# A change to a kernel

A Trainium2 kernel in Tile. Each change is traced through the code before it is run; then its result is given, and at the end why.

## The inputs

From the reference program:

~~~python
D_MODEL = 1024
BATCH = 1
SEQ = 256
DEPTH = 2
D_FF = 2816
EPS = 1e-6
Q_BLOCK = 128
NEG_INF = -1e30
MLA_HEADS = 8
MLA_NOPE_DIM = 64
MLA_ROPE_DIM = 32
MLA_V_DIM = 64
MLA_Q_RANK = 256
MLA_KV_RANK = 128
ROPE_BASE = 10000.0
DIFF_HEADS = 8
DIFF_HEAD_DIM = 32
POOL_WINDOWS = (2, 4, 8, 16)
POOL_GROUP = 128
POOL_WIDTH = POOL_GROUP * len(POOL_WINDOWS)
N_BRANCH = 3
BRANCH_WIDTH = 512
DIFF_QK = DIFF_HEADS * 2 * DIFF_HEAD_DIM
DIFF_V = DIFF_HEADS * 2 * DIFF_HEAD_DIM
GATE_WIDTH = N_BRANCH * D_MODEL
IN_SPLITS = (MLA_Q_RANK, MLA_KV_RANK, MLA_ROPE_DIM, DIFF_QK, DIFF_QK, DIFF_V, POOL_WIDTH, GATE_WIDTH)
IN_WIDTH = sum(IN_SPLITS)
HEAD_DIM = 64
D_PLE = 256
ATTN_Q_HEADS = 8
ATTN_KV_HEADS = 2
ATTN_GROUP = ATTN_Q_HEADS // ATTN_KV_HEADS
WINDOW = 128
ROPE_THETA = 500000.0
ROPE_DIM = HEAD_DIM // 4
MLSTM_HEADS = 4
MLSTM_CHUNK = 64
MLSTM_CONV = 4
GATE_CAP = 15.0
RWKV_HEADS = 4
RWKV_W_RANK = 64
RWKV_A_RANK = 64
RWKV_G_RANK = 128
RWKV_GN_EPS = 64e-5
def setup_inputs(seed=0):
    out = dict(first_inputs(seed))
    for name, value in second_inputs(seed + 1).items():
        if name != "x":
            out[name + "_2"] = value
    return out
def setup_inputs(seed=0):
    import zlib
    import numpy as np
    out = dict(_drawn_inputs(seed))
    spreads = {}
    factors = {'ffn1_norm': 2.886,
     'mla_q_norm': 8.0,
     'mla_kv_norm': 7.595,
     'diff_subln': 3.265,
     'pool_b': 3.71,
     'ffn2_norm': 3.968,
     'attn_sinks_2': 4.088,
     'mlstm_i_bias_2': 64.0,
     'rwkv_k_k_2': 34.408,
     'rwkv_ln_b_2': 8.0,
     'ln_ffn2_post_2': 3.016,
     'ln_ple_pre_2': 4.111}
    for name, (base, spread) in spreads.items():
        noise = np.random.default_rng([zlib.crc32(name.encode()), seed]).standard_normal(out[name].shape)
        drawn = base * np.exp(spread * noise) if base else spread * noise
        out[name] = __import__('jax').numpy.asarray(drawn.astype(out[name].dtype))
    for name, factor in factors.items():
        out[name] = (out[name] * factor).astype(out[name].dtype)
    return out
~~~

## The kernel

This version passes the check below. Parts that the changes do not touch are left out, as marked.

~~~python
import math
from contextlib import ExitStack, contextmanager
import numpy as np
import concourse.bass as bass
from concourse import mybir
F32 = mybir.dt.float32
F32R = mybir.dt.float32r
I32 = mybir.dt.int32
BF16 = mybir.dt.bfloat16
BF16_NP = mybir.dt.np(BF16)
AF = mybir.ActivationFunctionType
ALU = mybir.AluOpType
AX = mybir.AxisListType
PSUM = bass.MemoryType.PSUM
P = 128
T = 256
# ... lines 17 to 23 left out
EPS = 1e-6
# ... lines 25 to 31 left out
def _kchunks(w, nk):
    K, N = w.shape
    a = w.reshape(K // (P * nk), nk, P, N).transpose(0, 2, 1, 3)
    return np.ascontiguousarray(a).reshape(K // (P * nk), P, nk * N)
def _vec_names():
# ... lines 37 to 41 left out
    for l in range(DEPTH):
        out += [(f"b_{n}_{l}", 8) for n in ("f1i", "f1o", "mxi", "mxo", "f2i", "f2o", "pli", "plo", "mu")]
        out += [(f"b_{n}_{l}", 2) for n in ("w0", "a0", "kk", "ka", "rk", "lnw", "lnb", "mn")]
        out += [(f"b_cv_{l}", 16), (f"b_ib_{l}", 1), (f"b_fb_{l}", 1)]
    return out
def _const_names():
    return [("ident", 128), ("ones", 128), ("rot", 128),
            ("rot2", 128), ("icnt", 64), ("m4", 4), ("m2", 2), ("invf1", 1),
            ("invf2", 1)]
def _mask_names():
    return [("cz", 256), ("sw", 256), ("lz", 256), ("bd", 128), ("mk4", 512), ("mx1", 128), ("ms", 640), ("rst", 256)]
# ... lines 53 to 58 left out
def layout(inp):
# ... lines 60 to 111 left out
    for l in range(DEPTH):
        for n, k in (("f1i", "ln_ffn1_pre"), ("f1o", "ln_ffn1_post"), ("mxi", "ln_mix_pre"), ("mxo", "ln_mix_post"),
# ... lines 114 to 116 left out
            v[f"b_{n}_{l}"] = _cols(b[k][l])
# ... lines 118 to 133 left out
    d["vec"] = np.ascontiguousarray(np.concatenate([v[n] for n, _ in _vec_names()], axis=1))
# ... lines 135 to 154 left out
    m["mk4"] = np.concatenate([up * bd, inc * bd, up * bd, inc * bd], axis=1)
    m["mx1"] = ((p[:, None] + 1 == p[None, :]) & (p[:, None] % 2 == 0)).astype(np.float32)
    ms = []
    for z in (2, 4, 8, 16, 32):
        r, q = p[:, None] // z, p[None, :] // z
        ms.append(((r == q + 1) & (q % 2 == 0)).astype(np.float32))
# ... lines 161 to 171 left out
    c["m4"] = (p[:, None] // 32 == np.arange(4)[None]).astype(np.float32)
    c["m2"] = (p[:, None] // 64 == np.arange(2)[None]).astype(np.float32)
# ... lines 174 to 176 left out
    d["cst"] = np.ascontiguousarray(
        np.concatenate([np.asarray(c[n], np.float32) for n, _ in _const_names()], axis=1))
    d["msk"] = np.ascontiguousarray(
        np.concatenate([np.asarray(m[n]) for n, _ in _mask_names()], axis=1).astype(BF16_NP))
    return d
def two(b):
    return b.rearrange("p (a t) -> p a t", a=2)
def four(b):
    return b.rearrange("p (a t) -> p a t", a=4)
def bc(x, n):
    return x.unsqueeze(1).to_broadcast([x.shape[0], n, x.shape[1]])
class Net:
# ... lines 189 to 213 left out
    def phase(s, name, sb, ps):
        s.n += 1
        with s.tc.tile_pool(name=f"{name}_{s.n}", bufs=1, reuse_waits="tile") as a, \
# ... lines 217 to 221 left out
    def tile(s, shape, tag, dt=F32):
        s.n += 1
        pool, bufs = s.tags[tag]
        return pool.tile(shape, dt, tag=tag, name=f"{tag}_{s.n}", bufs=bufs)
    def t2(s, tag, dt=F32):
        return s.tile([P, 2, T], tag, dt)
    def ps(s, tag):
        return s.tile([P, 512], tag)
# ... lines 230 to 232 left out
    def c(s, name, lo=0, hi=None):
        o, w = s.coff[name]
        return s.cst[:, o + lo:o + (w if hi is None else hi)]
    def m(s, name, lo=0, hi=None):
        o, w = s.moff[name]
        return s.msk[:, o + lo:o + (w if hi is None else hi)]
    def fetch(s, out, ap):
        s.tc.keep_in_program_order(s.nc.sync.dma_start(out=out, in_=ap))
    def weights(s, aps, n=CH, parts=4, tags=("wh", "wl")):
# ... lines 242 to 244 left out
        for i in range(np_):
            for ap, n in zip(aps, ns):
                m = n // np_
                raws.append(s.tile([P, 1024], "raw"))
                s.fetch(raws[-1][:, :m], ap[:, i * m:(i + 1) * m])
        out = [Weight(n // parts) for n in ns]
        for i in range(parts):
            for j, w in enumerate(out):
# ... lines 253 to 256 left out
                w.parts.append((hi, lo))
# ... lines 258 to 276 left out
        s.nc.tensor.matmul(bank, lhsT=hi, rhs=a.rearrange("p a t -> p (a t)"), start=start, stop=False, skip_group_check=True)
        s.nc.tensor.matmul(bank[:, :T], lhsT=lo, rhs=a[:, 0], start=False, stop=stop, skip_group_check=True)
    def join(s, out, banks):
        for i, b in enumerate(banks):
            t = s.tile([P, T], "jn")
            s.nc.scalar.activation(t, b[:, T:], AF.Copy)
            s.nc.vector.tensor_tensor(out[:, i], b[:, :T], t, op=ALU.add)
    def gemm2(s, aps, act, tags, ws=None):
        ws = ws or s.weights(aps)
        bs = [[s.ps(t) for t in tags[2 * i:2 * i + 2]] for i in range(len(ws))]
        def tile(k, w, b):
            for j in range(2):
                s.mm2(b[j], w, k * T + j * P, act[k], k == 0, k == 7)
        if len(ws) > 1:
            for k in range(6):
                for w, b in zip(ws, bs):
                    tile(k, w, b)
            for w, b in zip(ws, bs):
                tile(6, w, b)
                tile(7, w, b)
        else:
            for j in range(2):
                for k in range(8):
                    s.mm2(bs[0][j], ws[0], k * T + j * P, act[k], k == 0, k == 7)
        return bs
# ... lines 302 to 306 left out
    def gemm(s, aps, act, tags=("mm", "mm", "mm"), width=256, ws=None, mid=None):
        ws = ws or s.weights(aps, 8 * width)
        bs = [s.ps(t) for _, t in zip(ws, tags)]
        def tile(k, w, b):
            width = w.m * len(w.parts) // 8
            for j in range(-(-width // P)):
                m = min(P, width - j * P)
                s.mm3(b[:m, j * T:(j + 1) * T], w, k * width + j * P, m, act[k], k == 0 and j == 0, k == 7)
        for k in range(6):
            for w, b in zip(ws, bs):
# ... lines 317 to 319 left out
        for w, b in zip(ws, bs):
            tile(6, w, b)
            tile(7, w, b)
        return bs
# ... lines 324 to 347 left out
    def warm(s, tag, n):
        b = s.ps(tag)
        for _ in range(n):
            s.chain(s.nc.tensor.matmul(b[:, :T].rearrange("p (a t) -> p a t", a=2), lhsT=s.zero, rhs=bc(s.zero, 2), start=True, stop=True))
    def spread(s, r, scale=1.0, tag="rb"):
        o = s.tile([P, T], tag)
        s.nc.scalar.activation(o, s.spread_ps(r), AF.Copy, scale=scale)
        return o
    def split(s, hi, lo, src, gain=None, pin=lambda i: i):
        nc = s.nc
        if gain is None:
            pin(nc.scalar.activation(hi, src, AF.Copy))
            pin(nc.vector.tensor_tensor(lo, src, hi.bitcast(F32), op=ALU.subtract))
        else:
            pin(nc.scalar.activation(hi, src, AF.Copy if isinstance(gain, float) else AF.Identity, scale=gain))
# ... lines 363 to 383 left out
        a.s, a.tag, a.per, a.ts = s, tag, per, {}
# ... lines 385 to 400 left out
    def tile(n, k, pin=lambda i: i):
        if n.gain:
            a = n.act[k]
            n.s.split(a[:, 0], a[:, 1], n.s.x[:, k], n.s.v(n.gain, k), pin)
# ... lines 405 to 421 left out
class Final(Norm):
# ... lines 423 to 425 left out
        n.both = s.tile([P, 8], "both")
        s.nc.vector.tensor_tensor(n.both, s.v(fin, 0, 8), s.v(gain, 0, 8), op=ALU.mult)
    def tile(n, k, pin=lambda i: i):
        a = n.act[k]
        n.s.split(a[:, 0], a[:, 1], n.s.x[:, k], n.both[:, k:k + 1], pin)
    def squares(n, b):
# ... lines 432 to 434 left out
        for i in range(2):
            s.nc.scalar.activation(sq[:, i], s.x[:, 2 * b + i], AF.Square, scale=s.v(n.fin, 2 * b + i))
# ... lines 437 to 456 left out
class Post:
# ... lines 458 to 469 left out
    def scale(p, o, bank):
# ... lines 471 to 473 left out
        s.chain(s.nc.scalar.activation(p.yg[o // 2][:, o % 2], bank[:, o % 2], AF.Copy, scale=s.v(p.gain, o)))
    def step(p, o, bank, late=False):
        s = p.s
        nc = s.nc
        if o in (6, 7):
            p.sq[o] = s.tile([P, T], "csum")
            s.chain(nc.scalar.activation(p.sq[o], bank[:, o % 2], AF.Square))
            p.held.append((o, bank))
# ... lines 482 to 485 left out
        if not late and (o < 2 or o in (6, 7)):
            for x in p.held:
                p.scale(*x)
# ... lines 489 to 501 left out
    def finish(p, eps, half, nxt, out=None):
# ... lines 503 to 519 left out
        def mul(k, n):
            y = p.yg[k // 2][:, k % 2:k % 2 + n]
            s.chain(nc.vector.tensor_tensor(y, y, bc(rb, n), op=ALU.mult))
# ... lines 523 to 542 left out
def ffn(s, nrm, wg, wu, wd, evac, ws=None, ahead=None, pre=None, mid=None):
# ... lines 544 to 547 left out
    def down(j, h, last):
        w, = s.weights([wd[j]], tags=("dh", "dl") if last else ("wh", "wl"))
        if last:
            ready.append(ahead and ahead())
        if not acc:
            acc.extend(s.ps("acc") for _ in range(4))
        order = [(kk, o) for o in Post.ORDER for kk in range(2)] if last else [(kk, o) for kk in range(2) for o in range(8)]
        for kk, o in order:
# ... lines 556 to 558 left out
            if last and kk == 1:
                evac(o, two(acc[o // 2]))
# ... lines 561 to 567 left out
    for j in range(NG):
# ... lines 569 to 582 left out
        nc.vector.tensor_tensor(ga, ga, bc(rb, 2), op=ALU.mult)
# ... lines 584 to 600 left out
def ffn_a(s, nrm, l, f, nxt, ws=None, ahead=None, pre=None, mid=None):
    nc, A = s.nc, s.A
    with s.phase("fa", dict(t=2, **FFN_SB), FFN_PS):
        rh = []
        def evac(o, bank):
            if o % 2 == 0:
                return
            if not rh:
                rh.append(s.spread(nrm.r, 0.5))
            t = s.t2("t")
            nc.vector.tensor_tensor(t, bank, bc(rh[0], 2), op=ALU.mult)
# ... lines 612 to 619 left out
    pi_ = s.tile([P, T], "row", I32)
    nc.scalar.dma_start(out=pi_, in_=pos_ap.to_broadcast([P, T]))
    ang, k, r = s.tile([P, T], "row"), s.tile([P, T], "row"), s.tile([P, T], "row")
# ... lines 623 to 641 left out
def distances(s, pos_ap):
    nc = s.nc
    pk, pq = s.tile([P, T], "row", I32), s.tile([P, 2], "posq", I32)
    nc.scalar.dma_start(out=pk, in_=pos_ap.to_broadcast([P, T]))
    nc.scalar.dma_start(out=pq, in_=pos_ap.rearrange("o (h p) -> (o p) h", p=P))
    hk, lk = s.tile([P, T], "row"), s.tile([P, T], "row")
    hq, lq = s.tile([P, 2], "v2"), s.tile([P, 2], "r2")
    for src, hi, lo in ((pk, hk, lk), (pq, hq, lq)):
        sh = s.tile([P, T], "row", I32)[:, :src.shape[1]]
# ... lines 651 to 654 left out
    dm = s.tile([P, 384], "dist")
    for h, o in ((1, slice(0, 256)), (0, slice(256, 384))):
        ks = slice(0, 256) if h else slice(0, 128)
        t = s.tile([P, T], "row")[:, ks]
# ... lines 659 to 661 left out
        nc.vector.scalar_tensor_tensor(dm[:, o], s.m("cz", 0 if h else P, 256), -1e3, t, op0=ALU.mult, op1=ALU.add)
    return dm
SMX = dict(mx=3, sm=3, rs=3)
def softmax_rows(s, sc):
    nc = s.nc
    mx, sm, rs = s.tile([P, 2], "mx"), s.tile([P, 2], "sm"), s.tile([P, 2], "rs")
    nc.vector.tensor_reduce(mx, sc, axis=AX.X, op=ALU.max, negate=True)
    for i in range(2):
        nc.scalar.activation(sc[:, i], sc[:, i], AF.Exp, bias=mx[:, i:i + 1], accum_out=sm[:, i:i + 1])
    nc.vector.reciprocal(rs, sm)
    return rs
def transposed(s, blocks):
# ... lines 674 to 678 left out
    nc.scalar.activation(t, b[:, :len(blocks) * P], AF.Copy)
# ... lines 680 to 685 left out
def mix_a(s, nrm, l, nxt, ws, ahead):
    with s.phase("ma", dict(th=6, y=2, qk=4, cc=4, sc=3, pT=2, qm=2, lam=3, o8=2, **SMX),
                 dict(S=2, PT=2, O=1)):
        return _mix_a(s, nrm, l, nxt, ws, ahead)
def _mix_a(s, nrm, l, nxt, ws, ahead):
# ... lines 691 to 693 left out
    bq, bk, bp = s.gemm(None, act, ("mm", "mm", "S"), ws=ws)
    rb = s.spread(nrm.r)
    r2 = bc(rb, 2)
    cq = s.t2("sc")
    nc.vector.tensor_tensor(cq, two(bq), r2, op=ALU.mult)
    ckv, kr = s.tile([P, T], "row"), s.tile([32, T], "row")
# ... lines 700 to 704 left out
    cka = s.t2("qm", F32R)
    s.split(cka[:, 0], cka[:, 1], ckv, s.v(f"a_kvn_{l}"))
    sq = s.t2("sc")
    nc.scalar.activation(sq, cq, AF.Square)
    sq1 = s.tile([P, T], "row")
    nc.vector.tensor_tensor(sq1, sq[:, 0], sq[:, 1], op=ALU.add)
    rq, _ = s.rstd(s.colsum(sq1), 2, 256 / 96, 96 * EPS)
    sq2 = s.tile([P, T], "row")
    nc.scalar.activation(sq2, ckv, AF.Square)
    rk, _ = s.rstd(s.colsum(sq2), 2, P)
    rkb = s.spread(rk)
    pin = s.tile([P, 4, T], "th")
    for j in range(2):
        b = s.gemm([A["a_win"][l, 7]], act)[0] if j else bp
        nc.vector.tensor_tensor(pin[:, 2 * j:2 * j + 2], two(b), r2, op=ALU.mult)
# ... lines 720 to 722 left out
    for c in range(3):
        b = s.ps("S")
# ... lines 725 to 728 left out
        if c < 2:
            for j in range(2):
                for e in range(2):
                    nc.scalar.activation(qT[4 * c + 2 * j + e][:64], b[e * 64:e * 64 + 64, j * T:(j + 1) * T], AF.Copy)
        else:
            qr = s.t2("sc")
            nc.scalar.activation(qr, two(b), AF.Copy)
            br = s.ps("PT")
            nc.tensor.matmul(br, lhsT=s.c("rot"), rhs=qr.rearrange("p a t -> p (a t)"), start=True, stop=True)
            qs = s.t2("sc")
            nc.vector.tensor_tensor(qs, two(br), bc(sin, 2), op=ALU.mult)
            nc.vector.tensor_tensor(qr, qr, bc(cos, 2), op=ALU.mult)
            nc.vector.tensor_tensor(qr, qr, qs, op=ALU.add)
            for h in range(8):
                nc.scalar.activation(qT[h][64:96], qr[32 * (h % 4):32 * (h % 4) + 32, h // 4], AF.Copy)
    bkr = s.ps("PT")
    nc.tensor.matmul(bkr[:32, :T], lhsT=s.c("rot")[:32, :32], rhs=kr, start=True, stop=True)
    ks = s.tile([32, T], "row")
# ... lines 747 to 749 left out
    for t in (kT.quad(0), kT.quad(1)):
        nc.scalar.activation(t[64:96], bc(kr, 4), AF.Copy)
    wkv, = s.weights([A["a_wukv"][l]], 1024, 2)
    for c in range(2):
        b = s.ps("S")
# ... lines 755 to 762 left out
    for h in range(2):
        b = s.ps("S")
        s.mm3t(b, wkv, 512, 512, cka, h, True, True)
        nc.scalar.activation(vm[:, h], b, AF.Copy, scale=rk[:, h:h + 1])
# ... lines 767 to 769 left out
    pq = Act(s, 4, "th", 2)
    cur = pin
    for st in range(4):
        sh = 1 << st
        dst = aa[st % 2]
        nc.vector.tensor_tensor(dst[:, st:, sh:], cur[:, st:, sh:], cur[:, st:, :T - sh], op=ALU.add)
        nc.vector.tensor_copy(dst[:, st:, :sh], cur[:, st:, :sh])
        m = s.tile([P, T], "row")
        nc.vector.scalar_tensor_tensor(m[:, 16:], dst[:, st, 16:], 0.5 / sh, pin[:, st, 16:], op0=ALU.mult, op1=ALU.subtract)
        nc.vector.tensor_tensor(m[:, :16], dst[:, st, :16], s.c("icnt", 16 * st, 16 * st + 16), op=ALU.mult)
        nc.vector.tensor_tensor(m[:, :16], m[:, :16], pin[:, st, :16], op=ALU.subtract)
        s.split(pq[st][:, 0], pq[st][:, 1], m)
        cur = dst
    for c in range(2):
        b = s.ps("S")
        for j in range(2):
            g = 2 * c + j
            s.mm3(b[:, j * T:(j + 1) * T], wp, g * P, P, pq[g], j == 0, True)
        for j in range(2):
            g = 2 * c + j
            y = s.tile([P, T], "row")
            nc.vector.tensor_scalar(y, b[:, j * T:(j + 1) * T], s.v(f"a_pb_{l}", g), s.v(f"a_ps_{l}", g),
                                    op0=ALU.add, op1=ALU.mult)
            s.split(yp[g][:, 0], yp[g][:, 1], y)
    dqk = Wide(s, 8, "cc")
    vd = []
    def proj(j):
        if j < 4:
            b, = s.gemm([A["a_win"][l, j]], act)
            nc.vector.scalar_tensor_tensor(dqk.pair(j), two(b), 32 ** -0.5 if j < 2 else 1.0, r2, op0=ALU.mult, op1=ALU.mult)
        else:
            if not vd:
                vd.append(s.tile([P, 2, 512], "cc"))
            b = s.gemm_t(A["a_win"][l, j], act)
            for h in range(2):
                nc.scalar.activation(vd[0][:, h, (j - 4) * T:(j - 3) * T], b[:, h * T:(h + 1) * T], AF.Copy,
                                     scale=nrm.r[:, h:h + 1])
    th = Wide(s, 24, "th")
    def gate(i):
        b, = s.gemm([A["a_win"][l, 8 + i]], act)
        g = th.pair(i)
        nc.vector.tensor_tensor(g, two(b), r2, op=ALU.mult)
        nc.scalar.activation(g, g, AF.Tanh, scale=0.5)
    def mla(qt):
        nk = P * (qt + 1)
        ob = s.ps("O")
        for pr in range(4):
            b = s.ps("S")
            for e in range(2):
                nc.tensor.matmul(b[:, e * nk:(e + 1) * nk], lhsT=qT[2 * pr + e][:96, qt * P:(qt + 1) * P],
                                 rhs=kT[2 * pr + e][:96, :nk], start=True, stop=True)
            sc = s.tile([P, 2, nk], "sc")
            nc.vector.scalar_tensor_tensor(sc, two(b[:, :2 * nk]), rq[:, qt:qt + 1], bc(s.m("cz", 0 if qt else P, 256), 2),
                                           op0=ALU.mult, op1=ALU.add)
            rs = softmax_rows(s, sc)
            for e in range(2):
                nc.vector.tensor_scalar(sc[:, e], sc[:, e], rs[:, e:e + 1], None, op0=ALU.mult)
            pt = transposed(s, [sc[:, e, j * P:(j + 1) * P] for e in range(2) for j in range(qt + 1)])
            for e in range(2):
                hd = 2 * pr + e
                for j in range(qt + 1):
                    i = e * (qt + 1) + j
                    nc.tensor.matmul(ob[e * 64:e * 64 + 64, pr * P:(pr + 1) * P], lhsT=vm[:, j, hd * 64:hd * 64 + 64],
                                     rhs=pt[:, i * P:(i + 1) * P], start=j == 0, stop=j == qt, skip_group_check=True)
            if pr == 3:
                ts = slice(qt * P, (qt + 1) * P)
                hi, lo = ym.halves(0, 4)
                s.split(hi[:, :, ts], lo[:, :, ts], four(ob))
            yield
    lv = s.v(f"a_lam_{l}", 0, 4)
    lp, le, nlam = (s.tile([P, 2], "lam") for _ in range(3))
    nc.vector.tensor_tensor(lp[:32], lv[:32, 0:2], lv[:32, 2:4], op=ALU.mult)
    lb = s.ps("st")
    nc.tensor.matmul(lb[:, :2], lhsT=s.c("ones")[:32], rhs=lp[:32], start=True, stop=True)
    nc.scalar.activation(le, lb[:, :2], AF.Exp)
    nc.vector.tensor_tensor(nlam[:, 0:1], le[:, 1:2], le[:, 0:1], op=ALU.subtract)
    nc.vector.tensor_scalar(nlam[:, 0:1], nlam[:, 0:1], lam0, None, op0=ALU.subtract)
    nc.vector.tensor_scalar(nlam[:, 1:2], s.v(f"a_sub_{l}"), 1.0 - lam0, None, op0=ALU.mult)
    def diff(qt):
        nk = P * (qt + 1)
# ... lines 850 to 866 stand in the diff
                nc.vector.scalar_tensor_tensor(sc[:, 0], sc[:, 0], rs[:, 0:1], sc[:, 1], op0=ALU.mult, op1=ALU.add)
                pt = transposed(s, [sc[:, 0, i * P:(i + 1) * P] for i in range(qt + 1)])
                for i in range(qt + 1):
                    nc.tensor.matmul(ob[:, hd * 64:hd * 64 + 64], lhsT=pt[:, i * P:(i + 1) * P],
                                     rhs=vd[0][:, i, hd * 64:hd * 64 + 64], start=i == 0, stop=i == qt, skip_group_check=True)
                if hd == 7:
                    o3 = ob.rearrange("p (a d) -> p a d", a=8)
                    o = s.tile([P, 8, 64], "qm")
                    nc.scalar.activation(o, o3, AF.Square)
                    ss = s.tile([P, 8], "o8")
                    nc.vector.tensor_reduce(ss, o, axis=AX.X, op=ALU.add)
                    r, _ = s.rstd(ss, 8, 64, tv="o8", tr="o8")
                    nc.vector.tensor_tensor(o, o3, r.unsqueeze(2).to_broadcast([P, 8, 64]), op=ALU.mult)
                    tb = s.ps("PT")
                    of = o.rearrange("p a d -> p (a d)")
                    for i in range(4):
                        nc.tensor.transpose(tb[:, i * P:(i + 1) * P], of[:, i * P:(i + 1) * P], s.c("ident"))
                    ts = slice(qt * P, (qt + 1) * P)
                    for i in range(2):
                        hi, lo = yd.pair(i)
                        s.split(hi[:, :, ts], lo[:, :, ts], four(tb)[:, 2 * i:2 * i + 2], nlam[:, 1:2])
                yield
    def items():
        yield from mla(1)
        yield from mla(0)
        yield from diff(1)
        yield from diff(0)
    it = items()
    for j in range(6):
        proj(j)
        next(it)
    for i in range(12):
        gate(i)
        for _ in range(2 if i < 6 else 1):
            next(it, None)
    for _ in it:
        pass
    ma = Act(s, 8)
    mg = Wide(s, 8, "qk")
    for n, y in ((2, yp), (0, ym), (1, yd)):
        for hf in range(2):
            w, = s.weights([A["a_wbr"][l, hf * 3 + n]])
            bs = [s.ps("S" if hf else "mm"), s.ps("S" if hf else "mm")]
            for k in range(4):
                for o in range(4):
                    s.mm3(bs[o // 2][:, (o % 2) * T:(o % 2 + 1) * T], w, k * 512 + o * P, P,
                          y[k], k == 0 and o % 2 == 0, k == 3)
            for i in range(2):
                g, m = th.pair(4 * n + 2 * hf + i), mg.pair(2 * hf + i)
                if n == 2:
                    nc.vector.scalar_tensor_tensor(m, g, 1.0, two(bs[i]), op0=ALU.add, op1=ALU.mult)
                else:
                    t = s.t2("sc")
                    nc.vector.scalar_tensor_tensor(t, g, 1.0, two(bs[i]), op0=ALU.add, op1=ALU.mult)
                    nc.vector.tensor_tensor(m, m, t, op=ALU.add)
                if n == 1:
                    s.split(*ma.pair(2 * hf + i), m, 0.5)
    def add(b, ps):
        xs = s.x[:, 2 * b:2 * b + 2]
        nc.vector.tensor_tensor(xs, xs, two(ps), op=ALU.add)
        nxt.step(b)
    b0, b1 = s.gemm([A["a_wout"][l, 0], A["a_wout"][l, 1]], ma)
    add(0, b0)
    add(1, b1)
    ws = [s.weights([A["a_wout"][l, j]]) for j in (2, 3)]
    ready = ahead()
    for j in (2, 3):
        b, = s.gemm(None, ma, ("S",), ws=ws[j - 2])
        add(j, b)
    nxt.finish()
    return ready
def rwkv(s, nrm, l, rb, first, wrk, yh, yl):
    nc, A = s.nc, s.A
    act, r2 = nrm.act, bc(rb, 2)
    U = Wide(s, 8, "ra")
    def shift(j, b):
        u, d = s.t2("ud"), s.t2("ud")
        nc.vector.tensor_tensor(u, two(b), r2, op=ALU.mult)
        nc.vector.tensor_tensor(d[:, :, 1:], u[:, :, :T - 1], u[:, :, 1:], op=ALU.subtract)
        nc.vector.tensor_scalar(d[:, :, 0:1], u[:, :, 0:1], -1.0, None, op0=ALU.mult)
        for i in range(2):
            nc.vector.scalar_tensor_tensor(U[2 * j + i], d[:, i], s.v(f"b_mu_{l}", 2 * j + i), u[:, i], op0=ALU.mult, op1=ALU.add)
    half, omk, gam = s.tile([P, 4], "half"), s.tile([P, 2], "omk"), s.tile([P, 2, 4], "gam")
    nc.vector.tensor_scalar(half[:, 0:2], s.v(f"b_w0_{l}", 0, 2), 0.5, None, op0=ALU.mult)
    nc.vector.tensor_scalar(half[:, 2:4], s.v(f"b_a0_{l}", 0, 2), 0.5, None, op0=ALU.mult)
    nc.vector.tensor_scalar(omk, s.v(f"b_ka_{l}", 0, 2), -1.0, 1.0, op0=ALU.mult, op1=ALU.add)
    b3, b1, b0 = first
    shift(3, b3)
    tw, sg = s.tile([P, T], "row"), s.tile([P, T], "sg")
    nc.scalar.activation(tw[:64], U[6][:64], AF.Tanh)
    nc.scalar.activation(tw[64:], U[6][64:], AF.Copy)
    nc.scalar.activation(sg, U[7], AF.Tanh, scale=0.5)
    nc.vector.tensor_scalar(sg, sg, 1.0, None, op0=ALU.add)
    yield
    bw, ba = s.ps("rw"), s.ps("rw")
    for b, o in ((bw, 0), (ba, 256)):
        for j in range(2):
            nc.tensor.matmul(b[:, j * T:(j + 1) * T], lhsT=wrk[:, o + j * P:o + (j + 1) * P], rhs=tw, start=True, stop=True)
    lw, a = s.t2("el"), s.t2("el")
    for j in range(2):
        nc.scalar.activation(lw[:, j], bw[:, j * T:(j + 1) * T], AF.Tanh, bias=half[:, j:j + 1], scale=0.5)
        nc.scalar.activation(a[:, j], ba[:, j * T:(j + 1) * T], AF.Tanh, bias=half[:, 2 + j:3 + j], scale=0.5)
    cdec = -0.5 * math.exp(-0.5)
    nc.vector.tensor_scalar(lw, lw, 1.0, cdec, op0=ALU.add, op1=ALU.mult)
    nc.vector.tensor_scalar(a, a, 1.0, 0.5, op0=ALU.add, op1=ALU.mult)
    LE = s.tile([P, 2, 2, T], "ra")
    L, E = LE[:, 0], LE[:, 1]
    for j in range(2):
        nc.vector.tensor_tensor_scan(L[:, j], s.m("rst"), lw[:, j], 0.0, op0=ALU.mult, op1=ALU.add)
    nc.scalar.activation(E, L, AF.Exp)
    Ei, Ep = s.t2("el"), s.t2("el")
    nc.scalar.activation(Ei, L, AF.Exp, scale=-1.0)
    ep4, l4, e4 = (x.rearrange("p a (c t) -> p a c t", c=4) for x in (Ep, L, E))
    nc.vector.memset(ep4[:, :, :, 0:1], 1.0)
    for j in range(2):
        nc.scalar.activation(ep4[:, j, :, 1:], l4[:, j, :, :63], AF.Exp)
    nc.vector.tensor_copy(gam.unsqueeze(3), e4[:, :, :, 63:64])
    yield
    shift(1, b1)
    b2, = s.gemm([A["b_win_r"][l, 2]], act)
    k3 = U.pair(1)
    sq, kk = s.t2("el"), s.t2("el")
    for j in range(2):
        kc = s.v(f"b_kk_{l}", j)
        nc.scalar.activation(sq[:, j], U[2 + j], AF.Square, scale=kc)
        nc.vector.tensor_scalar(kk[:, j], U[2 + j], kc, None, op0=ALU.mult)
    bs = s.ps("st")
    for h in range(2):
        for j in range(2):
            nc.tensor.matmul(bs[:, (2 * h + j) * 2:(2 * h + j) * 2 + 2], lhsT=sq[:, j, h * P:(h + 1) * P], rhs=s.c("m2"),
                             start=True, stop=True)
    v8, rn = s.tile([P, 8], "t8"), s.tile([P, 8], "t8")
    nc.vector.tensor_scalar(v8, bs[:, :8], 1e-24, None, op0=ALU.max)
    nc.gpsimd.tensor_tensor(rn, v8, s.mhalf[:, :8], op=ALU.pow)
    yield
    bn = s.ps("rw")
    rx = s.tile([P, 8, 64], "ud")
    nc.vector.tensor_copy(rx, rn.unsqueeze(2).to_broadcast([P, 8, 64]))
    rxf = rx.rearrange("p a d -> p (a d)")
    for j in range(2):
        for h in range(2):
            q = (2 * h + j) * 2
            nc.tensor.matmul(bn[:, j * T + h * P:j * T + (h + 1) * P],
                             lhsT=rxf[:, q * 64:(q + 2) * 64], rhs=s.c("ident"), start=True, stop=True)
    k2 = s.t2("el")
    for j in range(2):
        nc.vector.tensor_scalar(k2[:, j], a[:, j], s.v(f"b_ka_{l}", j), omk[:, j:j + 1], op0=ALU.mult, op1=ALU.add)
    nc.vector.tensor_tensor(k2, k2, k3, op=ALU.mult)
    nc.vector.tensor_tensor(kk, kk, two(bn), op=ALU.mult)
    AR, BK = s.tile([P, 4, 2, P], "rp"), s.tile([P, 2, 2, T], "ra")
    v4 = lambda x: x.rearrange("p a (h t) -> p (a h) t", h=2)
    nc.vector.scalar_tensor_tensor(AR[:, :, 0], v4(kk), -1.0, v4(Ep), op0=ALU.mult, op1=ALU.mult)
# ... lines 1019 to 1027 stand in the diff
    yield
    bon = s.tile([P, 2, 2, T], "rp")
    for j in range(2):
        nc.vector.scalar_tensor_tensor(bon[:, 0, j], U[j], s.v(f"b_rk_{l}", j), k2[:, j], op0=ALU.mult, op1=ALU.mult)
    bb = s.ps("rw")
    bdf = s.tile([P, P], "bdf")
    nc.vector.tensor_copy(bdf, s.m("bd"))
    nc.tensor.matmul(bb, lhsT=bdf, rhs=bon[:, 0].rearrange("p a t -> p (a t)"), start=True, stop=True)
    nc.vector.tensor_tensor(bon[:, 0], two(bb), U.pair(2), op=ALU.mult)
    bg = s.ps("rw")
    for j in range(2):
        nc.tensor.matmul(bg[:, j * T:(j + 1) * T], lhsT=wrk[:, 512 + j * P:512 + (j + 1) * P], rhs=sg, start=True, stop=True)
    nc.scalar.activation(bon[:, 1], two(bg), AF.Copy, scale=0.5)
    for j in range(2):
        nc.scalar.activation(bon[:, 0, j], bon[:, 0, j], AF.Identity, bias=s.v(f"b_lnb_{l}", j))
    yield
    def tok(dst, f):
        b = s.ps("rw")
        for h in range(2):
            for j in range(2):
                nc.tensor.transpose(b[:, (2 * h + j) * P:(2 * h + j + 1) * P], f(j, h), s.c("ident"))
        nc.scalar.activation(dst, two(b), AF.Copy)
    tA, tV = s.tile([P, 2, 2, T], "rp"), s.tile([P, 2, 2, T], "rp")
    Bt, Kt, At, Vt = tA[:, 0], tA[:, 1], tV[:, 0], tV[:, 1]
    hs = lambda h: slice(h * P, (h + 1) * P)
# ... lines 1053 to 1067 stand in the diff
    tok(Kt, lambda j, h: BK[:, 1, j, hs(h)])
    tok(Bt, lambda j, h: BK[:, 0, j, hs(h)])
    X, T_, Z = (s.tile([P, 8, P], "ra") for _ in range(3))
    for h in range(2):
        for i in range(2):
            o = slice(4 * h + 2 * i, 4 * h + 2 * i + 2)
            nc.vector.tensor_tensor(X[:, o], un[2 * h + i][:, :, T:T + P], bc(s.m("mx1"), 2), op=ALU.mult)
        o = slice(4 * h, 4 * h + 4)
        nc.vector.tensor_tensor(X[:, o], X[:, o], nb4(s.c("ident")), op=ALU.add)
        b = s.ps("rw")
        for i in range(4):
            nc.tensor.transpose(b[:, i * P:(i + 1) * P], X[:, 4 * h + i], s.c("ident"))
        nc.scalar.activation(T_[:, o], four(b), AF.Copy)
    yield
    tok(At, lambda j, h: AR[:, 2 * j + h, 0])
    tok(Vt, lambda j, h: U[4 + j][:, hs(h)])
    for st in range(5):
        for h in range(2):
            o = slice(4 * h, 4 * h + 4)
            b = s.ps("rw")
            for i in range(4):
                u = 4 * h + i
                nc.tensor.matmul(b[:, i * P:(i + 1) * P], lhsT=unit(u, 2), rhs=T_[:, u], start=True, stop=True)
            nc.vector.tensor_tensor(Z[:, o], four(b), nb4(s.m("ms", st * P, (st + 1) * P)), op=ALU.mult)
        yield
        for h in range(2):
            o = slice(4 * h, 4 * h + 4)
            if st < 4:
                b = s.ps("rw")
                for i in range(4):
                    u = 4 * h + i
                    nc.tensor.matmul(b[:, i * P:(i + 1) * P], lhsT=X[:, u], rhs=Z[:, u], start=True, stop=True)
                nc.vector.tensor_tensor(T_[:, o], T_[:, o], four(b), op=ALU.add)
            b = s.ps("rw")
            for i in range(4):
                u = 4 * h + i
                nc.tensor.matmul(b[:, i * P:(i + 1) * P], lhsT=Z[:, u], rhs=X[:, u], start=True, stop=True)
            nc.vector.tensor_tensor(X[:, o], X[:, o], four(b), op=ALU.add)
        yield
    MV = s.t2("el")
    b = s.ps("rw")
    for u in range(8):
        h, c = u // 4, u % 4
        nc.tensor.matmul(b[:, u * 64:u * 64 + 64], lhsT=unit(u, 0), rhs=Vt[:, h, c * 64:c * 64 + 64], start=True, stop=True)
    nc.scalar.activation(MV, two(b), AF.Copy)
    TA = s.tile([P, 4, P], "el")
    b = s.ps("rw")
    for u in range(8):
        h, j, e, c = u // 4, (u % 4) // 2, u % 2, u % 4
        nc.tensor.matmul(b[e * 64:e * 64 + 64, (2 * h + j) * P:(2 * h + j + 1) * P], lhsT=At[:, h, c * 64:c * 64 + 64],
                         rhs=X[:, u], start=True, stop=True, skip_group_check=True)
    nc.scalar.activation(TA, four(b), AF.Copy)
    yield
    ub, yb = s.ps("rw"), s.ps("rw")
    for b, lf, rf in ((ub, lambda u: X[:, u], MV), (yb, lambda u: unit(u, 1), Vt)):
        for u in range(8):
            h, c = u // 4, u % 4
            nc.tensor.matmul(b[:, u * 64:u * 64 + 64], lhsT=lf(u), rhs=rf[:, h, c * 64:c * 64 + 64],
                             start=u == 0, stop=False, skip_group_check=True)
    def norm(h):
        y4 = yb.rearrange("p (a d) -> p a d", a=8)[:, 4 * h:4 * h + 4]
        b4 = lambda x: x.unsqueeze(2).to_broadcast([P, 4, 64])
        mu, ss = s.tile([P, 4], "t8"), s.tile([P, 4], "t8")
        nc.vector.tensor_reduce(mu, y4, axis=AX.X, op=ALU.add)
        nc.vector.tensor_scalar(mu, mu, 1.0 / 64, None, op0=ALU.mult)
        yc, sq = s.tile([P, 4, 64], "el"), s.tile([P, 4, 64], "el")
        nc.vector.tensor_tensor(yc, y4, b4(mu), op=ALU.subtract)
        nc.scalar.activation(sq, yc, AF.Square)
        nc.vector.tensor_reduce(ss, sq, axis=AX.X, op=ALU.add)
        rg, _ = s.rstd(ss, 4, 64, 64e-5, "t8", "t8")
        nc.vector.tensor_tensor(yc, yc, b4(rg), op=ALU.mult)
        yield
        ycf = yc.rearrange("p a d -> p (a d)")
        b = s.ps("rw")
        for j in range(2):
            nc.tensor.transpose(b[:, j * P:(j + 1) * P], ycf[:, j * P:(j + 1) * P], s.c("ident"))
        o = s.tile([P, 2, P], "el")
        for j in range(2):
            nc.vector.scalar_tensor_tensor(o[:, j], b[:, j * P:(j + 1) * P], s.v(f"b_lnw_{l}", j), bon[:, 0, j, hs(h)],
                                           op0=ALU.mult, op1=ALU.add)
        nc.vector.tensor_tensor(o, o, bon[:, 1, :, hs(h)], op=ALU.mult)
        s.split(yh[:, :, hs(h)], yl[:, :, hs(h)], o)
    Us = s.t2("el")
    S = None
    s.mark = {}
    for c in range(4):
        h, rs = c // 2, slice((c % 2) * 64, (c % 2) * 64 + 64)
        if S is not None:
            for j in range(2):
                o = slice(h * T + j * P, h * T + (j + 1) * P)
                ins = nc.tensor.matmul(ub[rs, o], lhsT=TA[:, 2 * h + j, rs], rhs=S[:, j], start=False, stop=True, skip_group_check=True)
            s.mark[f"ub{c}"] = ins.ins
        nc.scalar.activation(Us[rs, h], ub[rs, h * T:(h + 1) * T], AF.Copy)
        if S is not None:
            for j in range(2):
                o = slice(h * T + j * P, h * T + (j + 1) * P)
                nc.tensor.matmul(yb[rs, o], lhsT=AR[:, 2 * j + h, 1, rs], rhs=S[:, j], start=False, stop=False, skip_group_check=True)
        if c < 3:
            sb = s.ps("st")
            for j in range(2):
                o = slice(j * P, (j + 1) * P)
                nc.tensor.matmul(sb[:, o], lhsT=Kt[rs, h, o], rhs=Vt[rs, h, o], start=j == 0, stop=False, skip_group_check=True)
            for j in range(2):
                o = slice(j * P, (j + 1) * P)
# ... lines 1172 to 1174 left out
            for j in range(2):
                g = gam[:, j, c:c + 1]
                nc.vector.scalar_tensor_tensor(S1[:, j], sb[:, j * P:(j + 1) * P], g, s.m("bd"), op0=ALU.mult, op1=ALU.mult)
                if S is not None:
                    nc.vector.scalar_tensor_tensor(S1[:, j], S[:, j], g, S1[:, j], op0=ALU.mult, op1=ALU.add)
            S = S1
# ... lines 1181 to 1186 left out
        if c == 2:
            for _ in norm(0):
# ... lines 1189 to 1194 left out
def mlstm(s, nrm, l, rb, wif, yh, yl):
    nc, A = s.nc, s.A
    act, r2 = nrm.act, bc(rb, 2)
    b, = s.gemm(None, act, ws=wif)
    gi, gf, one = (s.tile([4, T], "row") for _ in range(3))
# ... lines 1200 to 1204 left out
    nc.scalar.activation(gi, gi, AF.Tanh, bias=bi[:4, 0:1], scale=1.0 / 15)
    nc.scalar.activation(gf, gf, AF.Tanh, bias=bi[:4, 1:2], scale=1.0 / 15)
    nc.scalar.activation(gf, gf, AF.Exp, scale=-15.0)
    nc.scalar.activation(gf, gf, AF.Ln, bias=1.0)
    nc.vector.memset(one, 1.0)
    G, M = s.tile([4, T], "row"), s.tile([4, T], "row")
    nc.vector.tensor_tensor_scan(G, one, gf, 0.0, op0=ALU.mult, op1=ALU.subtract)
    nc.vector.scalar_tensor_tensor(gi, gi, 15.0, G, op0=ALU.mult, op1=ALU.subtract)
    nc.vector.tensor_tensor_scan(M, one, gi, NEG, op0=ALU.mult, op1=ALU.max)
# ... lines 1214 to 1221 left out
    nc.scalar.activation(cm[:, 0:8], bt[:, 0:8], AF.Copy)
    nc.scalar.activation(cm[:, 8:16], bt[:, 8:16], AF.Exp)
    qk = s.tile([P, 4, T], "att")
    for c in range(2):
        b, = s.gemm([A["b_win_m"][l, c]], act)
        x, t = s.t2("sc"), s.t2("sc")
        nc.vector.tensor_tensor(x, two(b), r2, op=ALU.mult)
        for i in range(2):
            cv = lambda j: s.v(f"b_cv_{l}", 4 * j + 2 * c + i)
            o = qk[:, 2 * c + i]
            nc.scalar.activation(o, x[:, i], AF.Copy, scale=cv(3))
# ... lines 1233 to 1236 left out
        nc.scalar.activation(t, o, AF.Tanh, scale=0.5)
        nc.vector.scalar_tensor_tensor(o, t, 1.0, o, op0=ALU.add, op1=ALU.mult)
        yield
    qm = s.tile([P, 2, 2, T], "att")
    for e in range(2):
        nc.scalar.activation(qm[:, e], qk[:, 0:2], AF.Copy, scale=s.c("m2", e, e + 1))
# ... lines 1243 to 1245 left out
    for h in range(2):
        nc.scalar.activation(va[:, h, :, 0:64], b[:, h * T:(h + 1) * T].rearrange("p (a d) -> p a d", a=4), AF.Copy,
                             scale=nrm.r[:, h:h + 1])
# ... lines 1249 to 1251 left out
    nc.vector.tensor_tensor(so, two(bo), r2, op=ALU.mult)
    nc.scalar.activation(so, so, AF.Tanh, scale=0.5)
# ... lines 1254 to 1256 left out
    for hd in range(4):
        j, e = hd // 2, hd % 2
        bm = s.ps("PT")
        nc.tensor.matmul(bm[:, :T], lhsT=s.c("ident")[:4, hd:hd + 1].to_broadcast([4, P]), rhs=M[:4], start=True, stop=True)
        wm = s.tile([P, 384], "sc")
        nc.vector.scalar_tensor_tensor(wm[:, :T], s.m("lz"), NEG, bm[:, :T], op0=ALU.mult, op1=ALU.add)
        nc.vector.scalar_tensor_tensor(wm[:, T:], s.m("lz", 0, P), NEG, bm[:, P:T], op0=ALU.mult, op1=ALU.add)
        nc.scalar.activation(wm[:, :T], wm[:, :T], AF.Exp, bias=cm[:, hd:hd + 1])
        nc.scalar.activation(wm[:, T:], wm[:, T:], AF.Exp, bias=cm[:, 4 + hd:5 + hd])
        b = s.ps("S")
        nc.tensor.matmul(b[:, :T], lhsT=qk[:, 2 + j, :P], rhs=qm[:, e, j], start=True, stop=True)
        nc.tensor.matmul(b[:, T:T + P], lhsT=qk[:, 2 + j, P:], rhs=qm[:, e, j, P:], start=True, stop=True)
# ... lines 1269 to 1271 left out
        o0, o1 = (slice((2 * h + e) * 65, (2 * h + e) * 65 + 65) for h in range(2))
        nc.tensor.matmul(nb[:, o0], lhsT=wm[:, 0:P], rhs=va[:, 0, hd], start=True, stop=True, skip_group_check=True)
        nc.tensor.matmul(nb[:, o1], lhsT=wm[:, P:T], rhs=va[:, 0, hd], start=True, stop=False, skip_group_check=True)
        nc.tensor.matmul(nb[:, o1], lhsT=wm[:, T:], rhs=va[:, 1, hd], start=False, stop=True, skip_group_check=True)
        if e == 1:
            nc.scalar.activation(nu[:, :, 2 * j:2 * j + 2], nb[:, :260].rearrange("p (h a d) -> p h a d", h=2, a=2), AF.Copy)
# ... lines 1278 to 1281 left out
    q8 = s.tile([P, 8, 64], "sc")
# ... lines 1283 to 1290 left out
    rr, _ = s.rstd(ss, 8, 64, EPS, "t8", "t8")
    nc.vector.tensor_tensor(rr, rr, de, op=ALU.mult)
    h8 = s.tile([P, 8, 64], "sc")
# ... lines 1294 to 1300 left out
    nc.vector.scalar_tensor_tensor(so, so, 1.0, two(b), op0=ALU.add, op1=ALU.mult)
# ... lines 1302 to 1306 left out
def swa(s, nrm, l, rb, yh, yl):
    nc, A = s.nc, s.A
    act, r2 = nrm.act, bc(rb, 2)
# ... lines 1310 to 1312 left out
    def rope(x, n):
        b = s.ps("PT")
        nc.tensor.matmul(b[:, :n * T], lhsT=s.c("rot2"), rhs=x.rearrange("p a t -> p (a t)"), start=True, stop=True)
        t = s.tile([P, n, T], "sc")
        nc.vector.tensor_tensor(t, b[:, :n * T].rearrange("p (a t) -> p a t", a=n), bc(sin, n), op=ALU.mult)
        nc.vector.tensor_tensor(x, x, bc(cos, n), op=ALU.mult)
        nc.vector.tensor_tensor(x, x, t, op=ALU.add)
    b, = s.gemm([A["b_win_akv"][l]], act)
    kv = s.t2("sc")
    nc.vector.tensor_tensor(kv, two(b), r2, op=ALU.mult)
    bv = s.ps("S")
# ... lines 1324 to 1326 left out
    nc.scalar.activation(vt, bv[:, :T].rearrange("p (a t) -> p a t", a=2), AF.Copy)
    rope(kv[:, 0:1], 1)
    km = s.t2("km")
    for e in range(2):
        nc.vector.tensor_scalar(km[:, e], kv[:, 0], s.c("m2", e, e + 1), None, op0=ALU.mult)
    yield
    q = s.tile([P, 4, T], "att")
    for c in range(2):
        b, = s.gemm([A["b_win_aq"][l, c]], act)
        nc.vector.scalar_tensor_tensor(q[:, 2 * c:2 * c + 2], two(b), 0.125, r2, op0=ALU.mult, op1=ALU.mult)
        rope(q[:, 2 * c:2 * c + 2], 2)
        yield
    for qt in (1, 0):
        nk = P * (qt + 1)
        ob = s.ps("O")
        for i in range(4):
            b = s.ps("S")
            for e in range(2):
                nc.tensor.matmul(b[:, e * nk:(e + 1) * nk], lhsT=q[:, i, qt * P:(qt + 1) * P], rhs=km[:, e, :nk],
                                 start=True, stop=True)
            sc = s.tile([P, 2, nk], "sc")
            nc.vector.scalar_tensor_tensor(sc, bc(s.m("sw", 0 if qt else P, 256), 2), NEG, two(b[:, :2 * nk]),
                                           op0=ALU.mult, op1=ALU.add)
            mx, sm, es, rs = (s.tile([P, 2], "t8") for _ in range(4))
            sk2 = sk[:, 2 * i:2 * i + 2]
            nc.vector.tensor_reduce(mx, sc, axis=AX.X, op=ALU.max)
# ... lines 1353 to 1355 left out
            for e in range(2):
                nc.scalar.activation(sc[:, e], sc[:, e], AF.Exp, bias=mx[:, e:e + 1], accum_out=sm[:, e:e + 1])
# ... lines 1358 to 1360 left out
            for e in range(2):
                nc.vector.tensor_scalar(sc[:, e], sc[:, e], rs[:, e:e + 1], None, op0=ALU.mult)
            pt = transposed(s, [sc[:, e, j * P:(j + 1) * P] for e in range(2) for j in range(qt + 1)])
            for e in range(2):
                for j in range(qt + 1):
                    n = e * (qt + 1) + j
                    nc.tensor.matmul(ob[e * 64:e * 64 + 64, i * P:(i + 1) * P], lhsT=vt[:, j, e * 64:e * 64 + 64],
                                     rhs=pt[:, n * P:(n + 1) * P], start=j == 0, stop=j == qt, skip_group_check=True)
            if i == 3:
                ts = slice(qt * P, (qt + 1) * P)
# ... lines 1371 to 1374 left out
def mix_b(s, nrm, l, nxt, ws, ahead):
    nc, A = s.nc, s.A
    with s.phase("mb", dict(ra=7, rp=4, el=6, ud=2, sg=1, half=1, omk=1, gam=1, S_=2, bdf=1, t8=12), dict(rw=2)):
        wrk = s.tile([P, 768], "ra")
        s.fetch(wrk, A["b_wrk"][l])
        wif = s.weights([A["b_win_if"][l]], 512, 1, ("el", "el"))
        first = s.gemm(None, nrm.act, ("mm", "mm", "rw"), ws=ws)
        rb = s.spread(nrm.r)
        y = Act(s, 8)
        rw = rwkv(s, nrm, l, rb, first, wrk, *y.pair(3))
        next(rw)
        with s.phase("mb1", dict(att=2, va=1, cm=1, so=1, nu=1, sink=1, km=1, vt=1, sc=3, pT=1), dict(S=1, PT=1, O=1)):
# ... lines 1387 to 1400 left out
            for _ in items():
                next(rw, None)
# ... lines 1403 to 1405 left out
            for _ in rw:
                pass
            tiles(2, w2, range(4))
        with s.phase("mb2", dict(yg=4), dict(accB=2, up=1)):
# ... lines 1410 to 1417 left out
            for o in Post.ORDER:
# ... lines 1419 to 1421 left out
                post.step(o, two(acc[o // 2]))
# ... lines 1423 to 1434 left out
def block_b(s, n, ws, out):
# ... lines 1436 to 1438 left out
    for l in range(DEPTH):
# ... lines 1440 to 1445 left out
        with s.phase("pl", dict(pj=2), {}):
            pj = Wide(s, 8, "pj")
            def proj():
                for b in range(4):
# ... lines 1450 to 1454 left out
                    nc.scalar.activation(pj.pair(b), two(ps), AF.Copy)
            def early():
                pt = s.t2("ga")
                s.fetch(pt, A["pT"][l])
                pa.append(s.tile([P, 2, 2, T], "pt", F32R))
# ... lines 1460 to 1466 left out
            with s.phase("pg", dict(yg=4, pg=2), dict(pgb=4, up=1)):
                post = Post(s, f"b_plo_{l}")
                def gate(k, n, ps):
                    g = s.t2("pg")[:, :n]
                    nc.vector.tensor_tensor(g, ps, bc(rb, n), op=ALU.mult)
                    nc.scalar.activation(g, g, AF.Tanh, scale=0.5)
# ... lines 1473 to 1479 left out
                bs = s.gemm(None, m.act, ("mm", "mm", "pgb"), ws=ws, mid=lambda: rb.append(s.spread(m.r)))
                rb = rb[0]
                w3 = s.weights([A["b_wpg"][l, 3]])
                for j in range(3):
                    gate(2 * j, 2, two(bs[j]))
                ws = None if last else ahead_ffn(s, "b", 1, l + 1)()
                for j in range(2):
# ... lines 1487 to 1489 left out
                    gate(6 + j, 1, two(b)[:, 0:1])
                for o in range(8):
                    post.scale(o, pj.pair(o // 2))
# ... lines 1493 to 1531 left out
~~~

## The check

Each version is built for the chip and then run in the instruction-level simulator with its race detector on. The run must end, and the outputs must be finite and agree with the reference within bounds. A version can fail by a data race, a semaphore race, a deadlock, NaN or inf, wrong values, a read of memory that it has not written, or a refusal by the build. The simulator fills memory that was never written with NaN and refuses most reads of bytes that still belong to an earlier tile. Tile gives a tile its slot at its first write; tiles of one tag take their slots in the order in which the code first writes them, while other ready work may be reordered; a deadlock over slots is found when the kernel is built. The race detector takes semaphore waits and drains, with what follows from them, as order. Queue order serves between TensorE's matmuls and transposes, except in the row-tile case below; on another engine it does not order a compute instruction's write after an earlier compute instruction's read, whatever the distance. It also counts as data races, when nothing orders them, two engines on one PSUM bank and 32-partition quadrant, reads included; two matmuls from different row tiles of one tiling mode into one bank and quadrant; and two Pool instructions in which different Q7 cores both read or both write the same 16 partitions, the cores being counted from each operand's start partition. A wait on an engine's compute instruction covers its earlier compute instructions. Most reads of SBUF or PSUM bytes last written under another tensor's name are refused, padding included.

## Change 1, to the kernel above

~~~diff
--- before.py
+++ after.py
@@ -850,17 +850,15 @@
         ob = s.ps("O")
         dm = s.dist[:, 0:256] if qt else s.dist[:, 256:384]
         for j in range(4):
-            qm = s.tile([P, 4, P], "qm")
-            for i in range(4):
-                nc.vector.tensor_scalar(qm[:, i], dqk[j][:, qt * P:(qt + 1) * P], s.c("m4", i, i + 1), None, op0=ALU.mult)
             for e in range(2):
                 hd = 2 * j + e
-                b = s.ps("S")
+                sc = s.tile([P, 2, nk], "sc")
+                bm = [s.ps("S")[:, :nk] for _ in range(2)]
                 for m in range(2):
-                    nc.tensor.matmul(b[:, m * nk:(m + 1) * nk], lhsT=qm[:, 2 * e + m], rhs=dqk[4 + j][:, :nk],
-                                     start=True, stop=True)
-                sc = s.tile([P, 2, nk], "sc")
-                nc.vector.scalar_tensor_tensor(sc, bc(dm, 2), -(2.0 ** -(hd + 1)), two(b[:, :2 * nk]), op0=ALU.mult, op1=ALU.add)
+                    g = slice((2 * e + m) * 32, (2 * e + m) * 32 + 32)
+                    nc.tensor.matmul(bm[m], lhsT=dqk[j][g, qt * P:(qt + 1) * P], rhs=dqk[4 + j][g, :nk], start=True, stop=True)
+                for m in range(2):
+                    nc.vector.scalar_tensor_tensor(sc[:, m], dm, -(2.0 ** -(hd + 1)), bm[m], op0=ALU.mult, op1=ALU.add)
                 rs = softmax_rows(s, sc)
                 nc.vector.tensor_tensor(rs[:, 1:2], rs[:, 1:2], nlam[:, 0:1], op=ALU.mult)
                 nc.vector.tensor_scalar(sc[:, 1], sc[:, 1], rs[:, 1:2], None, op0=ALU.mult)
@@ -1019,9 +1017,6 @@
     nc.vector.tensor_tensor(kk, kk, a, op=ALU.mult)
     nc.vector.tensor_tensor(BK[:, 0], kk, Ei, op=ALU.mult)
     nc.vector.tensor_tensor(BK[:, 1], k2, Ei, op=ALU.mult)
-    BKm = [s.tile([P, 2, 2, T], "ra") for _ in range(2)]
-    nc.vector.tensor_scalar(BKm[0], BK, s.c("m2", 0, 1), None, op0=ALU.mult)
-    nc.scalar.activation(BKm[1], BK, AF.Copy, scale=s.c("m2", 1, 2))
     shift(0, b0)
     nc.vector.tensor_tensor(AR[:, :, 1], v4(U.pair(0)), v4(E), op=ALU.mult)
     shift(2, b2)
@@ -1053,15 +1048,15 @@
     un = []
     for h in range(2):
         for j in range(2):
+            bs = [s.ps("rw"), s.ps("rw")]
+            for i in range(2):
+                for e in range(2):
+                    g = slice(e * 64, e * 64 + 64)
+                    nc.tensor.matmul(bs[e][:, i * T:(i + 1) * T], lhsT=BK[g, 1 - i, j, hs(h)],
+                                     rhs=AR[g, 2 * j + h].rearrange("p a t -> p (a t)"), start=True, stop=True)
+            un.append(s.tile([P, 2, 512], "ra"))
             for e in range(2):
-                u = 4 * h + 2 * j + e
-                b = s.ps("rw")
-                rhs = AR[:, 2 * j + h].rearrange("p a t -> p (a t)")
-                nc.tensor.matmul(b[:, 0:T], lhsT=BKm[e][:, 1, j, hs(h)], rhs=rhs, start=True, stop=True)
-                nc.tensor.matmul(b[:, T:], lhsT=BKm[e][:, 0, j, hs(h)], rhs=rhs, start=True, stop=True)
-                if u % 2 == 0:
-                    un.append(s.tile([P, 2, 512], "ra"))
-                nc.vector.tensor_tensor(un[u // 2][:, u % 2], b, s.m("mk4"), op=ALU.mult)
+                nc.vector.tensor_tensor(un[-1][:, e], bs[e], s.m("mk4"), op=ALU.mult)
             yield
     unit = lambda u, i: un[u // 2][:, u % 2, i * P:(i + 1) * P]
     nb4 = lambda x: bc(x, 4)
~~~

### Trace

1. The hunks.
- Hunk 1, `diff(qt)`: the masked copy `qm` (tag "qm", four VectorE `tensor_scalar` per j) goes. Each head now takes two PSUM tiles `bm` of tag "S" (2 slots). Each gets one matmul over 32 partitions `g` of `dqk[j]` and `dqk[4 + j]`. `sc` ("sc", 3 slots) is written by two `scalar_tensor_tensor`.
- Hunk 2, `rwkv`: `BKm` (two "ra" tiles, one VectorE and one ScalarE instruction) goes.
- Hunk 3, `rwkv`: two "rw" tiles `bs` (2 slots) per (h, j), four matmuls over 64 partitions `g` of `BK` and `AR`, one `un` tile ("ra", 7 slots) per trip, 4 yields in place of 8.

2. Hunk 1, values. `m4[p, i]` is 1 where `p // 32 == i`, so the old matmul contracted 128 rows with all but rows 32i..32i+31 of the query zeroed, i = 2e+m. The new slices are [0,32), [32,64) for e=0 and [64,96), [96,128) for e=1: the same rows. The query columns `qt*P:(qt+1)*P` and key columns `:nk` are unchanged. The second operation computes `dm * -(2^-(hd+1)) + bm[m]`, with `dm` [128, 256] at qt=1 and [128, 128] at qt=0, equal to nk. The sums match the old ones.

3. Hunk 1, operand legality. `lhsT` is [32, 128], `rhs` is [32, nk], both starting at partition 0, 32, 64 or 96; the output starts at PSUM partition 0. Is a start at 96 legal? The Trainium skill, "TensorE: Matmul & The Clock Gate", lists tile positions at 0/32/64/96 matching the operands' start partitions and reports a measured four-tile row packing at K=32; its quadrant 3 warning concerns the column group of the `xbus_sel` table. Both operands share `g`, so the row position is consistent. The body of `Wide` is left out; `dqk[j]` was already sliced as a [128, 256] operand and fed to a matmul. The VectorE instruction has one SBUF tensor, one PSUM tensor, an immediate and an SBUF output.

4. Hunk 1, row tiles against banks. The Trainium skill, "PSUM — Partial Sum Buffer", warns that different row tiles writing one bank and quadrant together collide, so queue order does not serve here. Within a head, `bm[0]` and `bm[1]` are separate tiles of one bank each. Call the two "S" slots A and B.
- hd=0: row 0 writes A, row 32 writes the other free slot or A after its release.
- hd=1: rows 64 and 96 reuse those slots.
- hd=7, and diff(0) after diff(1): the same pattern.
Does the row-64 matmul race the row-0 matmul in A? A slot is handed on only after the release of its tile, which follows `scalar_tensor_tensor(sc[:, m], dm, ..., bm[m])`. That read waits on the earlier matmul by semaphore, and the new matmul waits on the read. The chain passes through VectorE, so the two writes are ordered. Each tile has one writer with `start=True` and one reading engine.

5. Hunk 1, slots. "S" now needs two tiles per head. Which other "S" tiles are live? `gate(i)` calls `gemm` with tag "mm"; `mla` allocates `b` and reads it into `sc` before its `yield`; `diff` starts after `proj` ends (6 nexts, mla has 8 yields), and its trips run among the gates. `bp` was consumed into `pin` long before. The branch `bs` on "S" comes after the iterator is drained. `bm[0]` is released by a read needing only an "sc" slot; earlier `sc` and `g` work never waits on a later "S" tile. The `sc` allocation moved up in the text, but its first write is still the VectorE instruction after the matmuls. Tag "qm" only loses tiles; `o` at hd=7 still gets a slot once `cka` is released. No cycle forms.

6. Removed waits in hunk 1. The matmul previously reached `dqk[j]` through `qm`. It now reads `dqk[j][g]` directly, written by `scalar_tensor_tensor(dqk.pair(j), ...)` in `proj(0..3)` over all 128 partitions, under the same tile name, and Tile tracks that read as it does `dqk[4 + j]`. `dqk` lives longer only in that TensorE is its last reader; no printed line allocates "cc" after `vd`.

7. Hunks 2 and 3, values. `m2[p, e]` is 1 where `p // 64 == e`, matching `g`. Old columns 0:T used `BKm[e][:, 1, j]`, columns T: used index 0. New: i=0 gives `1 - i = 1` into 0:T, i=1 gives 0 into T:2T. `rhs` is `AR[g, 2j+h]` as [64, 256], `lhsT` [64, 128], output [128, 256]. Old u = 4h+2j+e put the result in `un[2h+j][:, e]`; the new list index after the append is 0, 1, 2, 3 for (0,0), (0,1), (1,0), (1,1), again 2h+j. `unit` reads the same data. `BK[:, 0]`, `BK[:, 1]`, `AR[:, :, 0]` and `AR[:, :, 1]` are fully written before this loop.

8. Hunk 3, banks. Issue order per trip: bs[0] row 0, bs[1] row 64, bs[0] row 0, bs[1] row 64. Each bank sees one row tile only, so queue order serves its two matmuls. The second `start=True` clears written-bits, not data, and nothing accumulates; `tensor_tensor(un[-1][:, e], bs[e], mk4)` reads all 512 written columns. On the next trip a slot may change row tile, but only after that VectorE read releases it, as in step 4.

9. Hunk 3, "rw" slots. The order of first writes is bs[0], bs[1], and both must be live: could TensorE stall? bs[1] needs the second slot. The previous "rw" tiles `bb` and `bg` are released by reads into `bon`, which need only an "rp" slot (AR, bon, tA, tV fill the 4). No "rw" tile is held across this loop; `ub` and `yb` come later. On later trips both slots free after the two VectorE reads, which depend on matmuls issued earlier.

10. "ra" slots, 7. The body of `Wide` is left out; with 4 KiB tiles `U` is two. Order: wrk, U quad 1, LE, U quad 0, BK: five. LE's last read is `AR[:, :, 1] = ... v4(E)`, wrk's is the `bg` matmul, U quad 0's the `bon` products. At the loop: U quad 1 (needed by `tok(Vt)`), BK, un0..un3 make six. X takes the seventh; `tok(Kt)` and `tok(Bt)` precede it and free BK for `T_`; `tok(Vt)` frees U quad 1 before Z is written. The old code held BK to the same point, plus two `BKm`, so pressure only falls.

11. Yields. `rwkv` now yields four fewer times, so its later stages interleave earlier with `mlstm` and `swa`. `next(rw, None)` tolerates exhaustion. Shared tags include "t8" (12 slots) and "row"; `mu`, `ss`, `rg` are short-lived and `sb` is consumed inside its chunk. Lines 1387 to 1400, lines 1403 to 1405 and the use of `s.mark` are left out.

12. Weighing. Values are equal in all hunks, slots close, and reads follow same-name writes. The riskiest new access is the row-tiled matmul into a reused bank, closed by `bm = [s.ps("S")[:, :nk] for _ in range(2)]` and `bs = [s.ps("rw"), s.ps("rw")]` with the VectorE read between reuses. A lesser risk is the operand start at partition 96. The version is expected to pass.

Verdict before the run: it passes the check (chance of passing: 77 in 100).

### Result

The version passed the check.

## Why change 1 passed

A near version failed with a data race:

~~~text
PsumBankConflict: PSUM bank conflict (core 0): PE WRITE(S_780_3705) and the earlier PE WRITE(S_780_3705) both use PSUM bank 4, partitions 0-31, and nothing orders them: the earlier instruction is PE instruction #1958 and engine PE is only synchronized with PE instructions through #1936. PSUM collision: two Tensor Engine matmuls from different row tiles (stationary operands at SBUF partitions 0 and 64, tiling mode 32x128) write the same PSUM bank quadrant (partitions 0-127 and 0-127) without ordering. The PE array runs different row tiles of one tiling mode concurrently; on trn2 this is NRT error 1004 (PSUM_COLLISION) at 4 or more fp32 columns per matmul and silently wrong sums at 1-2 columns [cut]
~~~

From that version to this one:

~~~diff
--- before.py
+++ after.py
@@ -851,16 +851,13 @@
         dm = s.dist[:, 0:256] if qt else s.dist[:, 256:384]
         for j in range(4):
-            bm = [s.ps("S"), s.ps("S")]
-            for e in range(2):
-                for m in range(2):
-                    g = slice((2 * e + m) * 32, (2 * e + m) * 32 + 32)
-                    nc.tensor.matmul(bm[m][:, e * nk:(e + 1) * nk], lhsT=dqk[j][g, qt * P:(qt + 1) * P], rhs=dqk[4 + j][g, :nk],
-                                     start=True, stop=True)
             for e in range(2):
                 hd = 2 * j + e
                 sc = s.tile([P, 2, nk], "sc")
+                bm = [s.ps("S")[:, :nk] for _ in range(2)]
                 for m in range(2):
-                    nc.vector.scalar_tensor_tensor(sc[:, m], dm, -(2.0 ** -(hd + 1)), bm[m][:, e * nk:(e + 1) * nk],
-                                                   op0=ALU.mult, op1=ALU.add)
+                    g = slice((2 * e + m) * 32, (2 * e + m) * 32 + 32)
+                    nc.tensor.matmul(bm[m], lhsT=dqk[j][g, qt * P:(qt + 1) * P], rhs=dqk[4 + j][g, :nk], start=True, stop=True)
+                for m in range(2):
+                    nc.vector.scalar_tensor_tensor(sc[:, m], dm, -(2.0 ** -(hd + 1)), bm[m], op0=ALU.mult, op1=ALU.add)
                 rs = softmax_rows(s, sc)
                 nc.vector.tensor_tensor(rs[:, 1:2], rs[:, 1:2], nlam[:, 0:1], op=ALU.mult)
~~~

The change holds because no PSUM tile takes writes from two row tiles. The likeliest break was in `diff`, where the 32-partition slices `g` put the four score matmuls on row tiles at partitions 0, 32, 64 and 96.

The near version allocated `bm = [s.ps("S"), s.ps("S")]` once per j, outside the `e` loop. So `bm[0]` took the row-0 matmul (e=0) and the row-64 matmul (e=1) in disjoint columns, with only queue order between them. The message matches: both writes name one tile, `S_780_3705`, with stationary operands at partitions 0 and 64 in mode 32x128.

The rule stands in the message and in the Trainium skill, "PSUM — Partial Sum Buffer": different row tiles of one tiling mode may not write one bank and quadrant at once, and software must synchronise them.

The passing line is `bm = [s.ps("S")[:, :nk] for _ in range(2)]` inside the `e` loop. Each tile has one matmul, and a slot passes to another row tile only after `scalar_tensor_tensor(sc[:, m], dm, ..., bm[m])` has read it.

In `rwkv`, `bs[e]` takes two matmuls, both with the same `g`, so queue order serves. Behaviour on a chip was not run.

The trace in hindsight. Step 4 decided it: one matmul per `bm` tile, with slot reuse ordered through the VectorE read. Step 8 closed the same risk for `bs[e]`. Steps 1 and 11 are false on the yields: in the `un` loop of `rwkv` the `yield` is an unchanged line after the `e` loop, inside the `j` loop, so both versions yield four times there. Step 3 is loose: in the old code `dqk[j]` went only to `tensor_scalar`, and it was `dqk[4 + j]` that fed a matmul, as step 6 has it. Neither slip bears on the verdict.

The pass settles, for the build and simulator only, the operand start at partition 96 (step 3) and the "S", "rw" and "ra" slot counts (steps 5, 9, 10).

Steps 3 and 10 rested on the left-out body of `Wide`; step 10 guessed 4 KiB tiles for `U`. Step 11 left the interleaving lines and the use of `s.mark` open rather than closed.

To carry over. When masked full-height matmuls are replaced by partition-sliced ones, list for each PSUM tile the start partitions of the operands that write it. Two different starts in one tiling mode into one bank and quadrant need separate tiles, or a wait or an explicit drain that orders them, such as a semaphore-ordered read between them; disjoint columns do not help.
